# A change to a kernel

A Trainium2 kernel in raw Bass. Each change is traced through the code before it is run; then its result is given, and at the end why.

## The inputs

From the reference program:

~~~python
D_MODEL = 2048
BATCH = 1
SEQ = 512
DEPTH = 1
GRID_W = 64
CTX_LEN = 256
HEAD_DIM = 128
A_Q_HEADS = 6
A_KV_HEADS = 2
B_Q_HEADS = 6
B_KV_HEADS = 2
CONV_CH = D_MODEL - (A_Q_HEADS + B_Q_HEADS) * HEAD_DIM
CONV_WIDTH = 3
WINDOW = 128
Q_BLOCK = 128
ROPE_BASE = 10000.0
ROPE_PAIRS = HEAD_DIM // 4
NORM_EPS = 1e-6
NEG_INF = -1e30
ATTN_SCALE = HEAD_DIM ** -0.5
FFN_HIDDEN = ((8 * D_MODEL + 3 * 256 - 1) // (3 * 256)) * 256
KV_W_A = A_KV_HEADS * HEAD_DIM
KV_W_B = B_KV_HEADS * HEAD_DIM
OFF_AK = 0
OFF_AV = OFF_AK + KV_W_A
OFF_BK = OFF_AV + KV_W_A
OFF_BV = OFF_BK + KV_W_B
KV_COLS = OFF_BV + KV_W_B
OFF_AQ = KV_COLS
OFF_BQ = OFF_AQ + A_Q_HEADS * HEAD_DIM
OFF_CONV = OFF_BQ + B_Q_HEADS * HEAD_DIM
IN_COLS = OFF_CONV + 3 * CONV_CH
N_MOD = 6
kernel_name = "hybrid_parallel_groups_dit_block"
_drawn_inputs = setup_inputs
def setup_inputs(seed: int = 0) -> dict:
    key = jax.random.key(seed)
    ks = jax.random.split(key, 20)
    f32 = jnp.float32
    D, F, L = D_MODEL, FFN_HIDDEN, DEPTH
    def nrm(k, shape, scale):
        return jax.random.normal(k, shape, f32) * scale
    return {
        "x": nrm(ks[0], (BATCH, SEQ, D), 1.0),
        "c": nrm(ks[1], (BATCH, D), 1.0),
        "ctx": nrm(ks[2], (BATCH, CTX_LEN, D), 1.0),
        "c_ctx": nrm(ks[3], (D,), 1.0),
        "w_ada": nrm(ks[4], (L, D, N_MOD * D), D ** -0.5),
        "b_ada": nrm(ks[5], (L, N_MOD * D), 0.01),
        "g_mix_pre": 1.0 + nrm(ks[6], (L, D), 0.02),
        "g_mix_post": 1.0 + nrm(ks[7], (L, D), 0.02),
        "g_ffn_pre": 1.0 + nrm(ks[8], (L, D), 0.02),
        "g_ffn_post": 1.0 + nrm(ks[9], (L, D), 0.02),
        "w_in": nrm(ks[10], (L, D, IN_COLS), D ** -0.5),
        "q_norm": 1.0 + nrm(ks[11], (L, HEAD_DIM), 0.02),
        "k_norm": 1.0 + nrm(ks[12], (L, HEAD_DIM), 0.02),
        "sink": nrm(ks[13], (L, B_Q_HEADS), 1.0),
        "conv_w": nrm(ks[14], (L, CONV_WIDTH, CONV_CH), CONV_WIDTH ** -0.5),
        "w_out": nrm(ks[15], (L, D, D), D ** -0.5),
        "w_gate": nrm(ks[16], (L, D, F), D ** -0.5),
        "w_up": nrm(ks[17], (L, D, F), D ** -0.5),
        "w_down": nrm(ks[18], (L, F, D), F ** -0.5),
    }
def setup_inputs(seed=0):
    import zlib
    import numpy as np
    out = dict(_drawn_inputs(seed))
    spreads = {}
    factors = {'b_ada': 3.278,
     'g_mix_pre': 3.392,
     'g_mix_post': 4.75,
     'g_ffn_pre': 4.723,
     'g_ffn_post': 58.927,
     'q_norm': 35.022,
     'k_norm': 102.883,
     'sink': 8.0}
    for name, (base, spread) in spreads.items():
        noise = np.random.default_rng([zlib.crc32(name.encode()), seed]).standard_normal(out[name].shape)
        drawn = base * np.exp(spread * noise) if base else spread * noise
        out[name] = __import__('jax').numpy.asarray(drawn.astype(out[name].dtype))
    for name, factor in factors.items():
        out[name] = (out[name] * factor).astype(out[name].dtype)
    return out
~~~

## The kernel

This version passes the check below. Parts that the changes do not touch are left out, as marked.

~~~python
from contextlib import ExitStack
import concourse.bass as bass
from concourse import mybir
ALU = mybir.AluOpType
ACT = mybir.ActivationFunctionType
AX = mybir.AxisListType
F32 = mybir.dt.float32
F32R = mybir.dt.float32r
P = 128
D = 2048
KC = D // P
SEQ = 512
CTX = 256
TOK = SEQ + CTX
NQB = SEQ // P
HEADS = 12
A_HEADS = 6
GROUP = 3
FFN = 5632
EPS = 1e-6
NEG = -1e30
SCALE = float(P) ** -0.5
UCOLS = 256
UCH = 4
UNIT = UCH * UCOLS
RING = 4
ADA0_UNITS = 64
KV_JOBS = 4
CONV_JOBS = 6
Q_JOBS = 6
IN_JOBS = KV_JOBS + CONV_JOBS + Q_JOBS
OUT_JOBS = 8
GROUPS = FFN // (4 * P)
GROUP_UNITS = 24
U_IN = ADA0_UNITS - 2
U_OUT = U_IN + 4 * IN_JOBS
U_FFN = U_OUT + 4 * OUT_JOBS
U_END = U_FFN + GROUPS * GROUP_UNITS
U_C = U_IN + 4 * KV_JOBS
U_Q = U_C + 4 * CONV_JOBS
RSQRT_STEPS = 7
ADA0_BLOCKS = (0, 2, 1, 3)
ADA0_BANK = (0, 2, 0, 4)
FIRST = ADA0_UNITS
FIRST_RING = 8
X_TURN = 22
H_SPLIT = 48
EARLY_LOAD = 40
EARLY_PIECES = (54, 56, 58, 60, 62)
ADA_ITEM = 4
LAG = 2
OUT_ORDER = (0, 3, 1, 2)
BASE = 16512
R_H = BASE
R_C = R_H + 65536
R_QKV = R_C + 32768
R_STAGE = R_QKV + 49152
R_WHI = R_STAGE + 16384
R_WLO = R_WHI + 16384
R_ACC = R_WLO + 16384
R_SMALL = R_ACC + 4096
def ring(u):
    return (u - U_IN) % RING
def first_fills(slot):
    return len(range(slot, FIRST, FIRST_RING))
def slot_in(u):
    v = u - FIRST
    return v % 2, first_fills(v % 2) + v // 2 + 1
# ... lines 69 to 76 left out
def ffn_fills(slot):
    return first_fills(slot) + ((U_FFN - FIRST) // 2 if slot < 2 else 0)
def key_window(i):
    h, n = divmod(i, NQB)
    if h < A_HEADS:
        return 0, SEQ
    lo, hi = max(n - 1, 0), min(n + 2, NQB)
    return P * lo, P * (hi - lo)
def hybrid_block(nc, a, out):
    ctx = ExitStack()
    def sb(name, shape, at, dt=F32):
        return nc.alloc_sbuf_tensor_at(name, shape, dt, offset=at)
    def sem(name):
        return ctx.enter_context(nc.semaphore(name))
    with ctx:
        PS = ctx.enter_context(nc.psum_tensor("PS", [P, 8, 512], F32))
# ... lines 93 to 100 left out
        otok = sb("otok", [P, NQB, D], R_H + 32768)
# ... lines 102 to 111 left out
        ytok = sb("ytok", [P, NQB, D], R_C)
# ... lines 113 to 118 left out
        vv = sb("vv", [P, 6, 512], R_QKV + 36864)
        ktmp = sb("ktmp", [P, 8, TOK], R_QKV)
        xtok2 = sb("xtok2", [P, NQB, D], R_QKV)
        grow = sb("grow", [P, D], R_QKV + 32768)
        h2t = sb("h2t", [P, 3, SEQ], R_QKV + 32768)
        diag = sb("diag", [P, KC, P], R_QKV + 40960)
        facc = sb("facc", [P, KC, SEQ], R_QKV)
        hidhi = sb("hidhi", [P, 4, SEQ], R_QKV + 32768, F32R)
        hidlo = sb("hidlo", [P, 4, SEQ], R_QKV + 40960, F32R)
        stage = sb("stage", [P, RING, UNIT], R_STAGE)
        early = [sb(f"early{n}", [P, UNIT], R_C + o) for n, o in enumerate((8192, 12288, 24576, 28672))]
        whi = sb("whi", [P, RING, UNIT], R_WHI, F32R)
        wlo = sb("wlo", [P, RING, UNIT], R_WLO, F32R)
# ... lines 132 to 135 left out
        def small(name, shape, dt=F32):
            n = 4
            for s in shape[1:]:
                n *= s
            t = sb(name, shape, at[0], dt)
            at[0] += (n + 31) // 32 * 32
            return t
        ident = small("ident", [P, P])
        ones = small("ones", [P, P])
# ... lines 145 to 161 left out
        tss = small("tss", [P, 3, 4, NQB])
# ... lines 163 to 168 left out
        esink = small("esink", [P, 48])
# ... lines 170 to 174 left out
        def tap(t, c):
            return colB[:, 64 + 4 * t + c:65 + 4 * t + c]
# ... lines 177 to 183 left out
        o_tok = out.rearrange("(t p) n -> p t n", p=P)
        facc_tok = facc[:, :, :].rearrange("p (c t) n -> p c t n", c=4)
# ... lines 186 to 189 left out
        x2_in = sem("x2_in")
# ... lines 191 to 204 left out
        rms = sem("rms")
# ... lines 206 to 244 left out
        g_row = sem("g_row")
        g_kept = sem("g_kept")
        y_sq = sem("y_sq")
        y_gated = sem("y_gated")
        x1_done = sem("x1_done")
        x1_sq = sem("x1_sq")
        x1_diag = sem("x1_diag")
        facc_zero = sem("facc_zero")
        h2_turned = sem("h2_turned")
        h2_t = sem("h2_t")
        h2_hi = sem("h2_hi")
        h2_lo = sem("h2_lo")
        gate_done = sem("gate_done")
# ... lines 258 to 263 left out
        f_stat = sem("f_stat")
        f_scaled = sem("f_scaled")
        f_turned = sem("f_turned")
        f_kept_act = sem("f_kept_act")
        f_kept_dve = sem("f_kept_dve")
        o_made = sem("o_made")
        stored = sem("stored")
        block = ctx.enter_context(nc.Block())
        N_FIRST = 4
        N_CONST = 4 + 1 + 2 + 4 + 3
        def first_slot(u):
            n = u % FIRST_RING
            return stage[:, n, :] if n < RING else early[n - RING][:, :]
        @block.sync
        def _(sp):
            def w_load(slot, src):
                sp.dma_start(stage[:, slot, :].rearrange("p (k n) -> p k n", k=UCH), src).then_inc(stage_in[slot], 16)
            for u in range(FIRST):
                if u >= FIRST_RING:
                    sp.wait_ge(lo_ready, u - FIRST_RING + 1)
                b, k = divmod(u, KC)
                n = 1024 * ADA0_BLOCKS[b]
                sp.dma_start(first_slot(u), v_ada[:, k, n:n + 1024]).then_inc(stage_in[u % FIRST_RING], 16)
                if u == EARLY_LOAD:
                    sp.wait_ge(xsq, 6)
                    for q in range(2):
                        sp.dma_start(kstage[:, q, :].rearrange("p (k n) -> p k n", k=UCH),
                                     v_in[:, UCH * q:UCH * q + UCH, 0:UCOLS]).then_inc(early_in, 16)
            for q in (2, 3):
                sp.wait_ge(lo_ready, FIRST - FIRST_RING + q - 1)
                w_load(q % 2, v_in[:, 4 * q:4 * q + 4, 0:UCOLS])
            for start, end, job in ((1, KV_JOBS, 1), (KV_JOBS + Q_JOBS, IN_JOBS, KV_JOBS),
                                    (KV_JOBS, KV_JOBS + Q_JOBS, KV_JOBS + CONV_JOBS)):
                with sp.Fori(start, end) as j:
                    for q in range(4):
                        sp.wait_ge(lo_ready, U_IN - 1 + q + 4 * (job - start) + 4 * j)
                        w_load(q % 2, v_in[:, 4 * q:4 * q + 4, bass.ds(j * UCOLS, UCOLS)])
            with sp.Fori(0, OUT_JOBS) as j:
                for q in range(4):
                    k = UCH * OUT_ORDER[q]
                    src = v_out[:, k:k + UCH, bass.ds(j * UCOLS, UCOLS)]
                    sp.wait_ge(lo_ready, U_OUT - 1 + q + 4 * j)
                    w_load(q % 2, src)
            sp.wait_ge(lo_ready, U_FFN)
            sp.wait_ge(ada_used, 128)
            def ffn_loads(g):
                r = 0
                for pair in range(2):
                    for w in (v_gate, v_up):
                        for q in range(4):
                            sp.wait_ge(lo_ready, U_FFN - 3 + r + GROUP_UNITS * g)
                            w_load(r % RING, w[:, 4 * q:4 * q + 4, bass.ds(512 * g + UCOLS * pair, UCOLS)])
                            r += 1
                for d in range(8):
                    sp.wait_ge(lo_ready, U_FFN - 3 + r + GROUP_UNITS * g)
                    w_load(r % RING, v_down[:, bass.ds(4 * g, 4), UCOLS * d:UCOLS * d + UCOLS])
                    r += 1
            with sp.Fori(0, GROUPS) as g:
                ffn_loads(g)
            for t in range(NQB):
                sp.wait_ge(o_made, 2 * t + 2)
                sp.dma_start(o_tok[:, t, :], otok[:, t, :]).then_inc(stored, 16)
            sp.wait_ge(stored, 16 * NQB)
        @block.gpsimd
        def _(pool):
            nc.gpsimd.memset(ones[:], 1.0).then_inc(setup, 1)
            nc.gpsimd.memset(silp[:, :].bitcast(F32), 0.0).then_inc(setup, 1)
            ld = lambda dst, src: pool.dma_start(dst, src).then_inc(const_in, 16)
            for n, name in enumerate(("g_mix_pre", "g_mix_post", "g_ffn_pre", "g_ffn_post")):
                ld(rows[16 * n:16 * n + 16, 1, :], a[name].rearrange("(r n) -> r n", n=P))
            ld(rows[64:76, 1, :], a["conv_w"].rearrange("t (c n) -> (t c) n", n=P))
            ld(rows[76:77, 1, :], a["q_norm"].rearrange("(o n) -> o n", o=1))
            ld(rows[77:78, 1, :], a["k_norm"].rearrange("(o n) -> o n", o=1))
            for r, name in ((78, "q_norm"), (79, "k_norm")):
                w = a[name].rearrange("(o a h i) -> o a h i", o=1, a=2, h=2)
                d = rows[r:r + 1, 1, :].rearrange("p (a h i) -> p a h i", a=2, h=2)
                for h in range(2):
                    ld(d[:, :, h, :], w[:, :, 1 - h, :])
            ld(cosT[:], a["rope_cos"])
            ld(sinT[:], a["rope_sin"])
            ld(sinkc[:], a["sink"].rearrange("(o h) -> o h", o=1).broadcast_to([P, A_HEADS]))
            pool.dma_start(maskl[:], a["mask_left"]).then_inc(mask_in, 16)
            pool.dma_start(maskr[:], a["mask_right"]).then_inc(mask_in, 16)
            for j in range(8):
                pool.wait_ge(h_hi, 2 * j + 1)
                nc.gpsimd.tensor_tensor(hlo[:, j, :], xT[:, j, 0:SEQ], hhi[:, j, :].bitcast(F32), ALU.subtract)\
                    .then_inc(h_lo_pool, 1)
                pool.wait_ge(h_hi, 2 * j + 2)
                nc.gpsimd.tensor_tensor(clo[:, j, :], xT[:, j, SEQ:TOK], chi[:, j, :].bitcast(F32), ALU.subtract)\
                    .then_inc(h_lo_pool, 1)
            pool.wait_ge(lo_ready, FIRST - 4)
            for k in range(KC):
                if k >= 2:
                    pool.wait_ge(ada_used, k - 1)
                pool.dma_start(stage[:, 2 + k % 2, :], v_ada[:, k, 4096:5120]).then_inc(ada_in[k % 2], 16)
            with pool.Fori(1, 8) as b:
                for k in range(KC):
                    pool.wait_ge(ada_used, k - 1 + 16 * b)
                    pool.dma_start(stage[:, 2 + k % 2, :], v_ada[:, k, bass.ds(4096 + 1024 * b, 1024)])\
                        .then_inc(ada_in[k % 2], 16)
            pool.wait_ge(x1_done, NQB)
            nc.gpsimd.memset(facc[:, :, :].rearrange("p c n -> p (c n)"), 0.0).then_inc(facc_zero, 1)
        @block.scalar
        def _(act):
            def copy_(dst, src):
                return nc.scalar.activation(dst, src, ACT.Copy)
            def split_hi(u, slot, count):
                act.wait_ge(stage_in[slot], 16 * count)
                act.wait_ge(unit_used, u - RING + 1)
                copy_(whi[:, ring(u), :], stage[:, slot, :]).then_inc(hi_ready, 1)
            def sqrt_(use, dst, src):
                act.wait_ge(rms, RSQRT_STEPS * use + 1)
                nc.scalar.activation(dst, src, ACT.Sqrt).then_inc(rms, 1)
            ld = lambda dst, src: act.dma_start(dst, src).then_inc(first_in, 16)
            ld(rows[96:112, 0, :], a["c"].rearrange("o (r n) -> (o r) n", n=P))
# ... lines 379 to 386 left out
            def keep_row(b):
                n = 512 * ADA0_BANK[b]
                act.wait_ge(unit_used, KC * b + KC)
                if b:
                    act.wait_ge(row_turned, b)
                copy_(row4[:, :], psf[0:4, n:n + 1024]).then_inc(row_kept, 1)
            def keep_x(g):
                c, t = divmod(g, 6)
                act.wait_ge(x_turned, g + 1)
                copy_(xT[:, 4 * c:4 * c + 4, P * t:P * t + P],
                      PS[:, 4 + g % 2, :].rearrange("p (c n) -> p c n", c=4)).then_inc(x_kept, 1)
            def h_upper(j):
                act.wait_ge(h_t, 2 * j + 1)
                copy_(hhi[:, j, :], xT[:, j, 0:SEQ]).then_inc(h_hi, 1)
                act.wait_ge(h_t, 2 * j + 2)
                copy_(chi[:, j, :], xT[:, j, SEQ:TOK]).then_inc(h_hi, 1)
# ... lines 403 to 433 left out
            def swap(dst, src, done):
                for s in range(4):
                    act.dma_start(dst[32 * (s ^ 1):32 * (s ^ 1) + 32], src[32 * s:32 * s + 32]).then_inc(done, 16)
# ... lines 437 to 450 left out
            def k_swap_second(b):
                act.wait_ge(bank_dve, 2 * b + 1)
                act.wait_ge(kdone, 2 * b + 1)
                swap(ktmp[:, 7, 0:SEQ], ktmp[:, 1, 0:SEQ], kswap)
            def v_job(b):
                act.wait_ge(unit_used, U_IN + 8 * b + 8)
                for t in (0, 4):
                    copy_(vv[:, t:t + 2, UCOLS * b:UCOLS * b + UCOLS],
                          PS[:, 3 + t // 2, :].rearrange("p (t n) -> p t n", t=2)).then_inc(bank_act, 1)
# ... lines 460 to 510 left out
            def exp_item(i):
                h = i // NQB
                s0 = 1024 * (i % 2)
                lo, w = key_window(i)
                act.wait_ge(nb_done, i + 1)
                if i == 2:
                    act.wait_ge(qdone, HEADS)
                if i >= 3:
                    act.wait_ge(pt_turned, i - 2)
                sc = qss[:, 3, i:i + 1] if h < A_HEADS else SCALE
                nc.scalar.activation(prob[i % 3][:, 512 - w:TOK], psf[:, s0 + 512 - w:s0 + TOK], ACT.Exp,
                                     bias=nb[:, i:i + 1], scale=sc, accum_out=rsum[:, i:i + 1]).then_inc(p_done, 1)
                if h >= A_HEADS:
                    nc.scalar.activation(esink[:, i:i + 1], sinkc[:, h - A_HEADS:h - A_HEADS + 1], ACT.Exp,
                                         bias=nb[:, i:i + 1]).then_inc(es_done, 1)
# ... lines 526 to 542 left out
            def keep_conv_hi(c):
                act.wait_ge(conv_y, c + 1)
                copy_(hhi[:, 12 + c, :], gpre[:, c, :]).then_inc(o_hi, 1)
            def keep_o_hi(h):
                act.wait_ge(o_done, h + 1)
                copy_(hhi[:, h, :], PS[:, 6 + h % 2, :]).then_inc(o_hi, 1)
            for i in range(4 * HEADS + LAG):
                if i < 4 * HEADS:
                    exp_item(i)
                if i >= LAG:
                    keep_pt(i - LAG)
                if i == 0:
                    split_hi(U_OUT + 3, *slot_in(U_OUT + 3))
                if 1 <= i < 5:
                    keep_conv_hi(i - 1)
                if i % 4 == 1 and i > 8:
                    keep_o_hi(i // 4 - 2)
            keep_o_hi(HEADS - 1)
            for t in range(NQB):
                act.dma_start(xtok2[:, t, :], a["x"][P * t:P * t + P, :]).then_inc(x2_in, 16)
            def y_squares(j):
                for t in range(NQB):
                    act.wait_ge(bank_dve, 4 + 2 * j + t // 2 + 1)
                    if j or t:
                        act.wait_ge(y_sq, NQB * j + t)
                    nc.scalar.activation(ysq[:], ytok[:, t, UCOLS * j:UCOLS * j + UCOLS], ACT.Square,
                                         accum_out=yss[:, t, j:j + 1]).then_inc(y_sq, 1)
            def keep_gate_row(c):
                act.wait_ge(g_row, c + 1)
                copy_(grow[:, 512 * c:512 * c + 512], PS[:, 6 + c % 2, :]).then_inc(g_kept, 1)
            for u in range(U_OUT + 4, U_FFN + 4):
# ... lines 574 to 576 left out
                else:
                    act.wait_ge(stage_in[u - U_FFN], 16 * (ffn_fills(u - U_FFN) + 1))
                    act.wait_ge(unit_used, e)
                    copy_(whi[:, ring(u), :], stage[:, u - U_FFN, :]).then_inc(hi_ready, 1)
                if e in (U_OUT + 3, U_OUT + 4):
                    keep_gate_row(2 * (e - U_OUT - 3))
                    keep_gate_row(2 * (e - U_OUT - 3) + 1)
                if (e - U_OUT) % 4 == 0:
                    y_squares((e - U_OUT) // 4 - 1)
            sqrt_(4, tss[:, 0, 2, :], tss[:, 0, 1, :])
            for t in range(NQB):
                act.wait_ge(x1_done, t + 1)
                if t:
                    act.wait_ge(x1_sq, t)
                nc.scalar.activation(junk[:], ytok[:, t, :], ACT.Square, accum_out=tss[:, 1, 0, t:t + 1])\
                    .then_inc(x1_sq, 1)
            sqrt_(5, tss[:, 1, 2, :], tss[:, 1, 1, :])
            for j in range(KC):
                act.wait_ge(h2_turned, j + 1)
                if j >= 3:
                    act.wait_ge(h2_lo, j - 2)
                nc.scalar.activation(h2t[:, j % 3, :], PS[:, 4 + j % 2, :], ACT.Identity, bias=modc[:, 48 + j:49 + j],
                                     scale=gain[:, 3, j:j + 1]).then_inc(h2_t, 1)
                act.wait_ge(h2_t, j + 1)
                copy_(hhi[:, j, :], h2t[:, j % 3, :]).then_inc(h2_hi, 1)
# ... lines 602 to 611 left out
            def keep_f(c):
                act.wait_ge(f_turned, c + 1)
                for t in range(2):
                    copy_(facc_tok[:, c, t, :], PS[:, 4 + t, :]).then_inc(f_kept_act, 1)
            def ffn(g, last):
                for r in range(GROUP_UNITS):
                    def silu(half):
                        act.wait_ge(unit_used, U_FFN + 1 + r + GROUP_UNITS * g)
                        act.wait_ge(hid_lo, 4 * g + 2 * half)
                        for s in range(2):
                            nc.scalar.activation(sg[:, s, :], PS[:, s, :], ACT.Silu).then_inc(gate_done, 1)
                    def upper(half):
                        for s in range(2):
                            act.wait_ge(hid_done, 4 * g + 2 * half + s + 1)
                            copy_(hidhi[:, 2 * half + s, :], sg[:, s, :]).then_inc(hid_hi, 1)
                    if r in (3, 11):
                        silu(r // 8)
                    if r in (7, 15):
                        upper(r // 8)
                    if last and r >= 16:
                        squares(r - 16)
                        if r in (18, 20, 22):
                            keep_f(r // 2 - 9)
                    if not (last and r >= GROUP_UNITS - RING):
                        act.wait_ge(stage_in[r % RING], 16 * (ffn_fills(r % RING) + r // RING + 2) + 96 * g)
                        act.wait_ge(unit_used, U_FFN + 1 + r + GROUP_UNITS * g)
                        copy_(whi[:, r % RING, :], stage[:, r % RING, :]).then_inc(hi_ready, 1)
            with act.Fori(0, GROUPS - 1) as g:
                ffn(g, False)
            ffn(GROUPS - 1, True)
            sqrt_(6, tss[:, 2, 2, :], tss[:, 2, 1, :])
        @block.vector
        def _(dve):
            own = [0]
            def mark(ins):
                own[0] += 1
                ins.then_inc(dchain, 1)
                return own[0]
            def link(ins):
                dve.wait_ge(dchain, mark(ins))
            def split_lo(u, slot):
                dve.wait_ge(hi_ready, u + 1)
                nc.vector.tensor_tensor(wlo[:, ring(u), :], stage[:, slot, :], whi[:, ring(u), :].bitcast(F32),
                                        ALU.subtract).then_inc(lo_ready, 1)
            def rsqrt_head(use, dst, sums, n):
                nc.vector.tensor_scalar(dst, sums, 1.0 / n, EPS, ALU.mult, ALU.add).then_inc(rms, 1)
            def rsqrt_tail(use, mean, root, tmp):
                n = RSQRT_STEPS * use + 2
                steps = (
                    lambda: nc.vector.reciprocal(root, root),
                    lambda: nc.vector.tensor_tensor(tmp, root, root, ALU.mult),
                    lambda: nc.vector.tensor_tensor(tmp, tmp, mean, ALU.mult),
                    lambda: nc.vector.tensor_scalar(tmp, tmp, -0.5, 1.5, ALU.mult, ALU.add),
                    lambda: nc.vector.tensor_tensor(root, root, tmp, ALU.mult),
                )
                for step in steps:
                    dve.wait_ge(rms, n)
                    step().then_inc(rms, 1)
                    n += 1
                dve.wait_ge(rms, n)
# ... lines 672 to 681 left out
            def split_first(u):
                dve.wait_ge(hi_ready, u + 1)
                nc.vector.tensor_tensor(wlo[:, ring(u), :], first_slot(u), whi[:, ring(u), :].bitcast(F32),
                                        ALU.subtract).then_inc(lo_ready, 1)
# ... lines 686 to 700 left out
            def h_full(j):
                dve.wait_ge(x_kept, 6 * (j // 4) + 6)
                dve.wait_ge(mods, 4 * (j // 8) + 4)
                nc.vector.tensor_scalar(xT[:, j, 0:SEQ], xT[:, j, 0:SEQ], gain[:, 0, j:j + 1], modc[:, j:j + 1],
                                        ALU.mult, ALU.add).then_inc(h_t, 1)
                nc.vector.tensor_scalar(xT[:, j, SEQ:TOK], xT[:, j, SEQ:TOK], gain[:, 1, j:j + 1],
                                        modx[:, j:j + 1], ALU.mult, ALU.add).then_inc(h_t, 1)
# ... lines 708 to 763 left out
            def mod_block(b, sums=PS[:, 6, 0:8]):
                dve.wait_ge(ada_sum, b + 1)
                nc.vector.tensor_tensor(modc[:, 32 + 8 * b:40 + 8 * b], sums,
                                        bA[:, 32 + 8 * b:40 + 8 * b], ALU.add).then_inc(mod_add, 1)
            def k_job(b):
                dve.wait_ge(unit_used, U_IN + 8 * b + 4)
                nc.vector.tensor_copy(ktmp[:, 1, 0:SEQ], PS[:, 1, :]).then_inc(bank_dve, 1)
            def k_mean(s):
                dve.wait_ge(kstat, s + 1)
                rsqrt_head(1 + s, ktmp[:, 4, :], psf[:, 3072:3072 + TOK], P)
# ... lines 774 to 792 left out
            def v_job(b):
                dve.wait_ge(unit_used, U_IN + 8 * b + 8)
                nc.vector.tensor_copy(vv[:, 2:4, UCOLS * b:UCOLS * b + UCOLS],
                                      PS[:, 4, :].rearrange("p (t n) -> p t n", t=2)).then_inc(bank_dve, 1)
# ... lines 797 to 809 left out
            def z_job(j):
                for s in range(2):
                    c = 2 * (j - 4) + s
                    dve.wait_ge(bank_act, 8 + 2 * j + s + 1)
                    z = zpad[:, c, 1:SEQ + 1]
                    nc.vector.tensor_tensor(z, z, gpre[:, c, :], ALU.mult).then_inc(zdone, 1)
# ... lines 816 to 917 left out
            def keep_o_lo(h):
                dve.wait_ge(o_hi, 4 + h + 1)
                nc.vector.tensor_tensor(hlo[:, h, :], PS[:, 6 + h % 2, :], hhi[:, h, :].bitcast(F32), ALU.subtract)\
                    .then_inc(o_lo, 1)
            def keep_conv_lo(c):
                dve.wait_ge(o_hi, c + 1)
                dve.wait_ge(conv_y, c + 1)
                nc.vector.tensor_tensor(hlo[:, 12 + c, :], gpre[:, c, :], hhi[:, 12 + c, :].bitcast(F32),
                                        ALU.subtract).then_inc(o_lo, 1)
            for i in range(4 * HEADS + 1):
# ... lines 928 to 933 left out
                    keep_conv_lo(i - 2)
                if ADA_ITEM <= i < ADA_ITEM + KC:
                    ada_step()
                if i == ADA_ITEM + KC + 1:
                    dve.wait_ge(ada_kept, 1)
                    mod_block(5, adac[:])
                if i % 4 == 2 and i > 8:
                    keep_o_lo(i // 4 - 2)
            keep_o_lo(HEADS - 2)
            keep_o_lo(HEADS - 1)
            def gate_diag():
                dve.wait_ge(mod_add, 2)
                nc.vector.tensor_tensor(gain[:, 2, :], modc[:, 32:48], g_mix_post, ALU.mult).then_inc(mods, 1)
# ... lines 947 to 951 left out
            def y_job(j):
                dve.wait_ge(unit_used, U_OUT + 4 * j + 4)
                for s in range(2):
                    nc.vector.tensor_copy(ytok[:, 2 * s:2 * s + 2, UCOLS * j:UCOLS * j + UCOLS],
                                          PS[:, 2 * (j % 3) + s, :].rearrange("p (t n) -> p t n", t=2))\
                        .then_inc(bank_dve, 1)
            def y_gate(j):
                dve.wait_ge(y_sq, NQB * j + NQB)
                dve.wait_ge(g_kept, j // 2 + 1)
                y = ytok[:, :, UCOLS * j:UCOLS * j + UCOLS]
                g = grow[:, UCOLS * j:UCOLS * j + UCOLS].unsqueeze(1).broadcast_to([P, NQB, UCOLS])
                nc.vector.tensor_tensor(y, y, g, ALU.mult).then_inc(y_gated, 1)
# ... lines 964 to 973 left out
                    mod_block(7)
                split_lo(u, slot_in(u)[0] if u < U_FFN else u - U_FFN)
            dve.wait_ge(mod_add, 8)
            nc.vector.scalar_tensor_tensor(gain[:, 3, :], modc[:, 64:80], 1.0, g_ffn_pre, ALU.add, ALU.mult)\
                .then_inc(mods, 1)
            nc.vector.tensor_tensor(gain[:, 4, :], modc[:, 80:96], g_ffn_post, ALU.mult).then_inc(mods, 1)
            y_gate(OUT_JOBS - 1)
            link(nc.vector.tensor_reduce(tss[:, 0, 0, :], yss[:, :, :], AX.X, ALU.add))
            rsqrt_head(4, tss[:, 0, 1, :], tss[:, 0, 0, :], D)
            rsqrt_tail(4, tss[:, 0, 1, :], tss[:, 0, 2, :], tss[:, 0, 3, :])
            dve.wait_ge(y_gated, OUT_JOBS)
            dve.wait_ge(x2_in, 16 * NQB)
            for t in range(NQB):
                nc.vector.scalar_tensor_tensor(ytok[:, t, :], ytok[:, t, :], tss[:, 0, 2, t:t + 1], xtok2[:, t, :],
                                               ALU.mult, ALU.add).then_inc(x1_done, 1)
            dve.wait_ge(x1_sq, NQB)
            rsqrt_head(5, tss[:, 1, 1, :], tss[:, 1, 0, :], D)
            rsqrt_tail(5, tss[:, 1, 1, :], tss[:, 1, 2, :], tss[:, 1, 3, :])
            for t in range(NQB):
                nc.vector.tensor_scalar(diag[:, t, :], ident[:], tss[:, 1, 2, t:t + 1], None, ALU.mult)\
                    .then_inc(x1_diag, 1)
            for j in range(KC):
                dve.wait_ge(h2_hi, j + 1)
                nc.vector.tensor_tensor(hlo[:, j, :], h2t[:, j % 3, :], hhi[:, j, :].bitcast(F32), ALU.subtract)\
                    .then_inc(h2_lo, 1)
            dve.wait_ge(facc_zero, 1)
            def f_sums(d):
                for s in range(2):
                    n = 2 * d + s
                    dve.wait_ge(f_sq, n + 1)
                    if n == 0:
                        nc.vector.tensor_copy(fsum[:], tsq[:, 0, :]).then_inc(f_sqsum, 1)
                    else:
                        dve.wait_ge(f_sqsum, n)
                        nc.vector.tensor_tensor(fsum[:], fsum[:], tsq[:, s, :], ALU.add)\
                            .then_inc(f_sqsum, 1)
            def keep_f(c):
                dve.wait_ge(f_turned, c + 1)
                for t in (2, 3):
                    nc.vector.tensor_copy(facc_tok[:, c, t, :], PS[:, 4 + t, :]).then_inc(f_kept_dve, 1)
            def ffn(g, last):
                for r in range(GROUP_UNITS):
                    if r in (7, 15):
                        half = r // 8
                        dve.wait_ge(unit_used, U_FFN + 1 + r + GROUP_UNITS * g)
                        for s in range(2):
                            dve.wait_ge(gate_done, 4 * g + 2 * half + s + 1)
                            nc.vector.tensor_tensor(sg[:, s, :], PS[:, 2 + s, :], sg[:, s, :], ALU.mult)\
                                .then_inc(hid_done, 1)
                        for s in range(2):
                            dve.wait_ge(hid_hi, 4 * g + 2 * half + s + 1)
                            nc.vector.tensor_tensor(hidlo[:, 2 * half + s, :], sg[:, s, :],
                                                    hidhi[:, 2 * half + s, :].bitcast(F32), ALU.subtract)\
                                .then_inc(hid_lo, 1)
                    if r >= 16:
                        d = r - 16
                        dve.wait_ge(unit_used, U_FFN + 1 + r + GROUP_UNITS * g)
                        for s in range(2):
                            y = facc[:, 2 * d + s, :]
                            nc.vector.tensor_tensor(y, PS[:, 2 * (d % 2) + s, :], y, ALU.add)\
                                .then_inc(facc_done, 1)
                        if last and d:
                            f_sums(d - 1)
                        if last and d in (2, 4, 6):
                            keep_f(d // 2 - 1)
                    if not (last and r >= GROUP_UNITS - RING):
                        dve.wait_ge(hi_ready, U_FFN + RING + 1 + r + GROUP_UNITS * g)
                        nc.vector.tensor_tensor(wlo[:, r % RING, :], stage[:, r % RING, :],
                                                whi[:, r % RING, :].bitcast(F32), ALU.subtract).then_inc(lo_ready, 1)
# ... lines 1043 to 1045 left out
            f_sums(7)
            dve.wait_ge(f_stat, 1)
            rsqrt_head(6, tss[:, 2, 1, :], PS[:, 0, 0:NQB], D)
            rsqrt_tail(6, tss[:, 2, 1, :], tss[:, 2, 2, :], tss[:, 2, 3, :])
            dve.wait_ge(f_kept_act, 6)
            dve.wait_ge(f_kept_dve, 6)
            dve.wait_ge(f_turned, 4)
            for t in range(NQB):
                r1 = tss[:, 2, 2, t:t + 1]
                x1 = ytok[:, t, :]
                nc.vector.scalar_tensor_tensor(otok[:, t, 0:1536].rearrange("p (c n) -> p c n", c=3),
                                               facc_tok[:, 0:3, t, :], r1,
                                               x1[:, 0:1536].rearrange("p (c n) -> p c n", c=3),
                                               ALU.mult, ALU.add).then_inc(o_made, 1)
                nc.vector.scalar_tensor_tensor(otok[:, t, 1536:D], PS[:, 4 + t, :], r1, x1[:, 1536:D],
                                               ALU.mult, ALU.add).then_inc(o_made, 1)
        @block.tensor
        def _(pe):
            mm = nc.tensor.matmul
            def three(dst, w, x, start, stop):
                (w_hi, w_lo), (x_hi, x_lo) = w, x
                mm(dst, w_hi, x_hi, start=start, stop=False)
                mm(dst, w_hi, x_lo, start=False, stop=False)
                return mm(dst, w_lo, x_hi, start=False, stop=stop)
            def wt(slot, k, s):
                n = slot * UNIT + k * UCOLS + s * P
                return (whi[:, :, :].rearrange("p r n -> p (r n)")[:, n:n + P],
                        wlo[:, :, :].rearrange("p r n -> p (r n)")[:, n:n + P])
            pe.wait_ge(first_in, 16 * N_FIRST)
            nc.tensor.transpose(PS[:, 7, 0:128], rows[:, 0, :], ident[:]).then_inc(rows_turned, 1)
            def turn_rows(b):
                pe.wait_ge(row_kept, b + 1)
# ... lines 1078 to 1102 left out
            def k_unit(b, q, first):
                u = U_IN + 8 * b + q
                pe.wait_ge(lo_ready, u + 1)
                for i in range(UCH):
                    last = k_chunk(UCH * q + i, lambda s: wt(ring(u), i, s), first)
                last.then_inc(unit_used, 1)
# ... lines 1109 to 1113 left out
                def w(s):
                    n = UCOLS * i + P * s
                    return khi[:, q, n:n + P], klo[:, q, n:n + P]
# ... lines 1117 to 1148 left out
            def ada_reduce(b, bank=6, col=0):
                pe.wait_ge(ada_used, 16 * b + 16)
                pe.wait_ge(mod_add, b)
                for q in range(8):
                    last = mm(PS[:, bank, col + q:col + q + 1], acc[:, P * q:P * q + P], ones[:, 0:1], start=True, stop=True)
                last.then_inc(ada_sum, 1)
            def k_sum(s):
                pe.wait_ge(ksq, s + 1)
                if s:
                    pe.wait_ge(rms, RSQRT_STEPS + 1)
                mm(PS[:, 6, :], ones[:], ktmp[:, 2 + s, 0:SEQ], start=True, stop=True)
                mm(PS[:, 7, 0:CTX], ones[:], ktmp[:, 2 + s, SEQ:TOK], start=True, stop=True).then_inc(kstat, 1)
# ... lines 1161 to 1181 left out
            def banks_empty(n_act, n_dve):
                pe.wait_ge(bank_act, n_act)
                pe.wait_ge(bank_dve, n_dve)
# ... lines 1185 to 1226 left out
            def scores(i):
                h, n = divmod(i, NQB)
                kv = h // GROUP
                lo, w = key_window(i)
                if n == 0:
                    pe.wait_ge(qdone, h + 1)
                if i >= 2:
                    pe.wait_ge(p_done, i - 1)
                s0 = 1024 * (i % 2)
                qb = qT[:, h, P * n:P * n + P]
                mm(psf[:, s0 + 512 - w:s0 + 512], qb, kT[:, kv, lo:lo + w], start=True, stop=True)
                mm(psf[:, s0 + 512:s0 + TOK], qb, kT[:, kv, SEQ:TOK], start=True, stop=True).then_inc(s_done, 1)
# ... lines 1239 to 1253 left out
            def values(h, keys):
                kv = h // GROUP
                if 4 in keys:
                    pe.wait_ge(pt_kept, 4 * h + 4)
                    if h == 0:
                        pe.wait_ge(mod_add, 5)
                    if h >= 2:
                        pe.wait_ge(o_lo, 4 + h - 1)
                o = PS[:, 6 + h % 2, :]
                for k in keys:
                    every = h < A_HEADS or k >= 4
                    q0, q1 = (0, SEQ) if every else (P * max(k - 1, 0), P * min(k + 2, NQB))
                    last = mm(o[:, q0:q1], vv[:, k, P * kv:P * kv + P], pt[:, h % 2, k, q0:q1], start=(k == 4),
                              stop=(k == 3))
                if 3 in keys:
                    last.then_inc(o_done, 1)
            def out_unit(banks, q):
# ... lines 1271 to 1278 left out
                last.then_inc(unit_used, 1)
            def first_out_unit(q, chunks):
                pe.wait_ge(lo_ready, U_OUT + 1 + q)
                pe.wait_ge(o_lo, chunks)
                out_unit(0, q)
            def gate_row(c):
                pe.wait_ge(g_diag, c + 1)
                if c >= 2:
                    pe.wait_ge(g_kept, c - 1)
                for i in range(4):
                    last = mm(PS[:, 6 + c % 2, P * i:P * i + P], ones[:], diag[:, 4 * c + i, :], start=True, stop=True)
                last.then_inc(g_row, 1)
            for i in range(4 * HEADS + LAG):
                if i < 4 * HEADS:
                    scores(i)
                if i >= 6 and i % 4 != 1:
                    h, part = divmod(i - 6, 4)
                    values(h, ((4, 5), (0, 1), (2, 3))[part])
                if i == 4 * HEADS + 1:
                    pe.wait_ge(p_done, 4 * HEADS)
                    first_out_unit(0, 4 + 4)
                if i >= LAG:
                    turn(i - LAG)
            first_out_unit(1, 4 + 4)
            values(HEADS - 1, (4, 5, 0, 1, 2, 3))
            first_out_unit(2, 4 + 8)
            gate_row(0)
            gate_row(1)
            first_out_unit(3, 4 + HEADS)
            gate_row(2)
            gate_row(3)
            pe.wait_ge(g_kept, 4)
            pe.wait_ge(pt_kept, 4 * HEADS)
            with pe.Fori(0, 2) as i3:
                for r in range(3):
# ... lines 1314 to 1320 left out
            for q in range(4):
                pe.wait_ge(lo_ready, U_FFN - 3 + q)
                out_unit(2, q)
            def turn_x1(j):
                if j >= 2:
                    pe.wait_ge(h2_t, j - 1)
                for t in range(NQB):
                    last = mm(PS[:, 4 + j % 2, P * t:P * t + P], ytok[:, t, P * j:P * j + P], diag[:, t, :],
                              start=True, stop=True)
                last.then_inc(h2_turned, 1)
            def h2_chunk(j):
                if j + 2 < KC:
                    turn_x1(j + 2)
                pe.wait_ge(h2_lo, j + 1)
            pe.wait_ge(x1_diag, NQB)
            turn_x1(0)
            turn_x1(1)
            def turn_f(c):
                pe.wait_ge(f_scaled, 4 * c + 4)
                if c:
                    pe.wait_ge(f_kept_act, 2 * c)
                    pe.wait_ge(f_kept_dve, 2 * c)
                for t in range(NQB):
                    for i in range(4):
                        last = nc.tensor.transpose(PS[:, 4 + t, P * i:P * i + P],
                                                   facc[:, 4 * c + i, P * t:P * t + P], ident[:])
                last.then_inc(f_turned, 1)
            def ffn(g, first=False, last=False):
                r = 0
                for job in range(4):
                    if job < 2:
                        if not first:
                            pe.wait_ge(facc_done, 16 * g - 2 + 2 * job)
                    elif job == 2:
                        pe.wait_ge(gate_done, 2 + 4 * g)
                    else:
                        pe.wait_ge(hid_done, 2 + 4 * g)
                    for q in range(4):
                        pe.wait_ge(lo_ready, U_FFN + 1 + r + GROUP_UNITS * g)
                        product(2 * (job % 2), r % RING, q, q == 0, q == 3, (hhi, hlo),
                                h2_chunk if first and job == 0 else None).then_inc(unit_used, 1)
                        r += 1
                for d in range(8):
                    if d == 0:
                        pe.wait_ge(gate_done, 4 + 4 * g)
                    elif d >= 2:
                        pe.wait_ge(facc_done, 2 * (d - 1) + 16 * g)
                    pe.wait_ge(lo_ready, U_FFN + 1 + r + GROUP_UNITS * g)
                    product(2 * (d % 2), r % RING, 0, True, True, (hidhi, hidlo),
                            (lambda i: pe.wait_ge(hid_lo, 1 + i + 4 * g)) if d == 0 else None).then_inc(unit_used, 1)
                    r += 1
                    if last and d in (2, 4, 6):
                        turn_f(d // 2 - 1)
            pe.wait_ge(bank_dve, 4 + 2 * OUT_JOBS)
            ffn(0, first=True)
            with pe.Fori(1, GROUPS - 1) as g:
                ffn(g)
            ffn(GROUPS - 1, last=True)
            turn_f(3)
            pe.wait_ge(f_sqsum, KC)
            for t in range(NQB):
                last = mm(PS[:, 0, t:t + 1], fsum[:, P * t:P * t + P], ones[:, 0:1], start=True, stop=True)
            last.then_inc(f_stat, 1)
def shape_constants():
    import numpy as np
    grid_w, pairs = 64, P // 4
    inv = np.power(10000.0, -np.arange(pairs) / pairs).astype(np.float32)
    t = np.arange(SEQ)
    place = (t // grid_w, t % grid_w)
    cos, sin = np.zeros((P, SEQ), np.float32), np.zeros((P, SEQ), np.float32)
    for p in range(P):
        axis, half, i = p // 64, (p // 32) % 2, p % 32
        angle = place[axis].astype(np.float32) * inv[i]
        cos[p] = np.cos(angle.astype(np.float64))
        sin[p] = np.sin(angle.astype(np.float64)) * (1 if half else -1)
    q, k = np.arange(P)[:, None], np.arange(P)[None, :]
    return {
        "ident": np.eye(P, dtype=np.float32), "rope_cos": cos, "rope_sin": sin,
        "mask_left": np.where(k >= q, 0, NEG).astype(np.float32),
        "mask_right": np.where(k <= q, 0, NEG).astype(np.float32),
    }
_INS = ["x", "c", "ctx", "c_ctx", "w_ada", "b_ada", "g_mix_pre", "g_mix_post", "g_ffn_pre", "g_ffn_post",
        "w_in", "q_norm", "k_norm", "sink", "conv_w", "w_out", "w_gate", "w_up", "w_down"]
def kernel(**inputs):
# ... lines 1405 to 1411 left out
    for name, v in given.items():
        arrays[f"in_{name}"] = v
        ap = nc.dram_tensor(f"in_{name}", v.shape, mybir.dt.from_np(v.dtype), kind="ExternalInput").ap()
# ... lines 1415 to 1417 left out
    out = nc.dram_tensor("out", (1, SEQ, D), F32, kind="ExternalOutput").ap()
# ... lines 1419 to 1422 left out
~~~

## The check

Each version is built for the chip and then run in the instruction-level simulator with its race detector on. The run must end, and the outputs must be finite and agree with the reference within bounds. A version can fail by a data race, a semaphore race, a deadlock, NaN or inf, wrong values, a read of memory that it has not written, or a refusal by the build. The simulator fills memory that was never written with NaN and refuses most reads of bytes that still belong to an earlier tile.

## Change 1, to the kernel above

~~~diff
--- before.py
+++ after.py
@@ -122,6 +122,7 @@
         grow = sb("grow", [P, D], R_QKV + 32768)
         h2t = sb("h2t", [P, 3, SEQ], R_QKV + 32768)
         diag = sb("diag", [P, KC, P], R_QKV + 40960)
+        xh = sb("xh", [P, NQB, D], R_QKV)
         facc = sb("facc", [P, KC, SEQ], R_QKV)
         hidhi = sb("hidhi", [P, 4, SEQ], R_QKV + 32768, F32R)
         hidlo = sb("hidlo", [P, 4, SEQ], R_QKV + 40960, F32R)
@@ -248,7 +249,9 @@
         y_gated = sem("y_gated")
         x1_done = sem("x1_done")
         x1_sq = sem("x1_sq")
-        x1_diag = sem("x1_diag")
+        x1_pool = sem("x1_pool")
+        xh_act = sem("xh_act")
+        xh_dve = sem("xh_dve")
         facc_zero = sem("facc_zero")
         h2_turned = sem("h2_turned")
         h2_t = sem("h2_t")
@@ -267,6 +270,8 @@
         f_kept_act = sem("f_kept_act")
         f_kept_dve = sem("f_kept_dve")
         o_made = sem("o_made")
+        o_pool = sem("o_pool")
+        table = sem("table")
         stored = sem("stored")
         block = ctx.enter_context(nc.Block())
         N_FIRST = 4
@@ -321,9 +326,13 @@
             with sp.Fori(0, GROUPS) as g:
                 ffn_loads(g)
             for t in range(NQB):
-                sp.wait_ge(o_made, 2 * t + 2)
-                sp.dma_start(o_tok[:, t, :], otok[:, t, :]).then_inc(stored, 16)
-            sp.wait_ge(stored, 16 * NQB)
+                for part, (n, end) in enumerate(((0, 1536), (1536, D))):
+                    if t < 3 or part:
+                        sp.wait_ge(o_made, 2 * t + part + (t < 3))
+                    else:
+                        sp.wait_ge(o_pool, 1)
+                    sp.dma_start(o_tok[:, t, n:end], otok[:, t, n:end]).then_inc(stored, 16)
+            sp.wait_ge(stored, 32 * NQB)
         @block.gpsimd
         def _(pool):
             nc.gpsimd.memset(ones[:], 1.0).then_inc(setup, 1)
@@ -361,8 +370,19 @@
                     pool.wait_ge(ada_used, k - 1 + 16 * b)
                     pool.dma_start(stage[:, 2 + k % 2, :], v_ada[:, k, bass.ds(4096 + 1024 * b, 1024)])\
                         .then_inc(ada_in[k % 2], 16)
-            pool.wait_ge(x1_done, NQB)
+            pool.wait_ge(x2_in, 16 * NQB)
+            pool.wait_ge(rms, RSQRT_STEPS * 5)
+            nc.gpsimd.scalar_tensor_tensor(ytok[:, 3, :], ytok[:, 3, :], tss[:, 0, 2, 3:4], xtok2[:, 3, :],
+                                           ALU.mult, ALU.add).then_inc(x1_pool, 1)
+            pool.wait_ge(h2_turned, KC)
             nc.gpsimd.memset(facc[:, :, :].rearrange("p c n -> p (c n)"), 0.0).then_inc(facc_zero, 1)
+            pool.wait_ge(f_kept_act, 6)
+            pool.wait_ge(f_kept_dve, 6)
+            pool.wait_ge(rms, RSQRT_STEPS * 7)
+            nc.gpsimd.scalar_tensor_tensor(otok[:, 3, 0:1536].rearrange("p (c n) -> p c n", c=3),
+                                           facc_tok[:, 0:3, 3, :], tss[:, 2, 2, 3:4],
+                                           ytok[:, 3, 0:1536].rearrange("p (c n) -> p c n", c=3),
+                                           ALU.mult, ALU.add).then_inc(o_pool, 1)
         @block.scalar
         def _(act):
             def copy_(dst, src):
@@ -581,16 +601,23 @@
                 if e in (U_OUT + 3, U_OUT + 4):
                     keep_gate_row(2 * (e - U_OUT - 3))
                     keep_gate_row(2 * (e - U_OUT - 3) + 1)
+                if e == U_FFN:
+                    nc.scalar.activation(esink[:, 0:1], ones[:, 0:1], ACT.Sqrt).then_inc(table, 1)
                 if (e - U_OUT) % 4 == 0:
                     y_squares((e - U_OUT) // 4 - 1)
             sqrt_(4, tss[:, 0, 2, :], tss[:, 0, 1, :])
             for t in range(NQB):
-                act.wait_ge(x1_done, t + 1)
+                if t < 3:
+                    act.wait_ge(x1_done, t + 1)
+                else:
+                    act.wait_ge(x1_pool, 1)
                 if t:
                     act.wait_ge(x1_sq, t)
                 nc.scalar.activation(junk[:], ytok[:, t, :], ACT.Square, accum_out=tss[:, 1, 0, t:t + 1])\
                     .then_inc(x1_sq, 1)
             sqrt_(5, tss[:, 1, 2, :], tss[:, 1, 1, :])
+            act.wait_ge(rms, RSQRT_STEPS * 6)
+            nc.scalar.activation(xh[:, 3, :], ytok[:, 3, :], ACT.Copy, scale=tss[:, 1, 2, 3:4]).then_inc(xh_act, 1)
             for j in range(KC):
                 act.wait_ge(h2_turned, j + 1)
                 if j >= 3:
@@ -977,26 +1004,26 @@
             nc.vector.scalar_tensor_tensor(gain[:, 3, :], modc[:, 64:80], 1.0, g_ffn_pre, ALU.add, ALU.mult)\
                 .then_inc(mods, 1)
             nc.vector.tensor_tensor(gain[:, 4, :], modc[:, 80:96], g_ffn_post, ALU.mult).then_inc(mods, 1)
-            y_gate(OUT_JOBS - 1)
+            dve.wait_ge(y_sq, NQB * OUT_JOBS)
             link(nc.vector.tensor_reduce(tss[:, 0, 0, :], yss[:, :, :], AX.X, ALU.add))
             rsqrt_head(4, tss[:, 0, 1, :], tss[:, 0, 0, :], D)
+            y_gate(OUT_JOBS - 1)
             rsqrt_tail(4, tss[:, 0, 1, :], tss[:, 0, 2, :], tss[:, 0, 3, :])
             dve.wait_ge(y_gated, OUT_JOBS)
             dve.wait_ge(x2_in, 16 * NQB)
-            for t in range(NQB):
+            for t in range(3):
                 nc.vector.scalar_tensor_tensor(ytok[:, t, :], ytok[:, t, :], tss[:, 0, 2, t:t + 1], xtok2[:, t, :],
                                                ALU.mult, ALU.add).then_inc(x1_done, 1)
             dve.wait_ge(x1_sq, NQB)
             rsqrt_head(5, tss[:, 1, 1, :], tss[:, 1, 0, :], D)
             rsqrt_tail(5, tss[:, 1, 1, :], tss[:, 1, 2, :], tss[:, 1, 3, :])
-            for t in range(NQB):
-                nc.vector.tensor_scalar(diag[:, t, :], ident[:], tss[:, 1, 2, t:t + 1], None, ALU.mult)\
-                    .then_inc(x1_diag, 1)
+            for t in range(3):
+                nc.vector.tensor_scalar(xh[:, t, :], ytok[:, t, :], tss[:, 1, 2, t:t + 1], None, ALU.mult)\
+                    .then_inc(xh_dve, 1)
             for j in range(KC):
                 dve.wait_ge(h2_hi, j + 1)
                 nc.vector.tensor_tensor(hlo[:, j, :], h2t[:, j % 3, :], hhi[:, j, :].bitcast(F32), ALU.subtract)\
                     .then_inc(h2_lo, 1)
-            dve.wait_ge(facc_zero, 1)
             def f_sums(d):
                 for s in range(2):
                     n = 2 * d + s
@@ -1027,6 +1054,8 @@
                                 .then_inc(hid_lo, 1)
                     if r >= 16:
                         d = r - 16
+                        if d == 0:
+                            dve.wait_ge(facc_zero, 1)
                         dve.wait_ge(unit_used, U_FFN + 1 + r + GROUP_UNITS * g)
                         for s in range(2):
                             y = facc[:, 2 * d + s, :]
@@ -1049,14 +1078,16 @@
             rsqrt_tail(6, tss[:, 2, 1, :], tss[:, 2, 2, :], tss[:, 2, 3, :])
             dve.wait_ge(f_kept_act, 6)
             dve.wait_ge(f_kept_dve, 6)
-            dve.wait_ge(f_turned, 4)
             for t in range(NQB):
                 r1 = tss[:, 2, 2, t:t + 1]
                 x1 = ytok[:, t, :]
-                nc.vector.scalar_tensor_tensor(otok[:, t, 0:1536].rearrange("p (c n) -> p c n", c=3),
-                                               facc_tok[:, 0:3, t, :], r1,
-                                               x1[:, 0:1536].rearrange("p (c n) -> p c n", c=3),
-                                               ALU.mult, ALU.add).then_inc(o_made, 1)
+                if t < 3:
+                    nc.vector.scalar_tensor_tensor(otok[:, t, 0:1536].rearrange("p (c n) -> p c n", c=3),
+                                                   facc_tok[:, 0:3, t, :], r1,
+                                                   x1[:, 0:1536].rearrange("p (c n) -> p c n", c=3),
+                                                   ALU.mult, ALU.add).then_inc(o_made, 1)
+                if t == 0:
+                    dve.wait_ge(f_turned, 4)
                 nc.vector.scalar_tensor_tensor(otok[:, t, 1536:D], PS[:, 4 + t, :], r1, x1[:, 1536:D],
                                                ALU.mult, ALU.add).then_inc(o_made, 1)
         @block.tensor
@@ -1325,14 +1356,14 @@
                 if j >= 2:
                     pe.wait_ge(h2_t, j - 1)
                 for t in range(NQB):
-                    last = mm(PS[:, 4 + j % 2, P * t:P * t + P], ytok[:, t, P * j:P * j + P], diag[:, t, :],
-                              start=True, stop=True)
+                    last = nc.tensor.transpose(PS[:, 4 + j % 2, P * t:P * t + P], xh[:, t, P * j:P * j + P], ident[:])
                 last.then_inc(h2_turned, 1)
             def h2_chunk(j):
                 if j + 2 < KC:
                     turn_x1(j + 2)
                 pe.wait_ge(h2_lo, j + 1)
-            pe.wait_ge(x1_diag, NQB)
+            pe.wait_ge(xh_dve, 3)
+            pe.wait_ge(xh_act, 1)
             turn_x1(0)
             turn_x1(1)
             def turn_f(c):
@@ -1376,11 +1407,11 @@
             with pe.Fori(1, GROUPS - 1) as g:
                 ffn(g)
             ffn(GROUPS - 1, last=True)
-            turn_f(3)
             pe.wait_ge(f_sqsum, KC)
             for t in range(NQB):
                 last = mm(PS[:, 0, t:t + 1], fsum[:, P * t:P * t + P], ones[:, 0:1], start=True, stop=True)
             last.then_inc(f_stat, 1)
+            turn_f(3)
 def shape_constants():
     import numpy as np
     grid_w, pairs = 64, P // 4
~~~

### Trace

1. The hunks in order.
- New name `xh` at R_QKV, 32768 bytes per partition, the bytes of `xtok2`, `facc` and `ktmp`.
- Semaphores: `x1_diag` goes; `x1_pool`, `xh_act`, `xh_dve`, `o_pool`, `table` come.
- SP: eight stores (two per `t`), waits on `o_made` and `o_pool`, total `32 * NQB`.
- Pool: `scalar_tensor_tensor` on `ytok[:, 3, :]`, memset of `facc` moved behind `h2_turned`, a final `scalar_tensor_tensor` into `otok[:, 3, 0:1536]`.
- ACT: a Sqrt into `esink[:, 0:1]`; square of row block 3 waits on `x1_pool`; a scaled Copy into `xh[:, 3, :]`.
- DVE: `y_gate(7)` moved between head and tail of use 4; three STTs instead of four; `diag` scaling replaced by `xh`; `facc_zero` wait moved to `r == 16`; `f_turned` wait moved to `t == 0`; block 3's first part dropped.
- PE: `turn_x1` transposes `xh`; waits change; `turn_f(3)` goes after `f_stat`.

2. Does `xh` overwrite `xtok2` too early? Both are 4·2048·4 = 32768 bytes, so `xh[:, t]` is exactly `xtok2[:, t]`. Blocks 0..2: the DVE STTs read `xtok2` and raise `x1_done`; ACT waits `x1_done` 1, 2, 3 before its squares; DVE then has `dve.wait_ge(x1_sq, NQB)` before writing `xh`. Block 3: the Pool STT raises `x1_pool`, and ACT waits it before its square, ahead of its write of `xh[:, 3]`. All reads precede the writes, and the x1 sources of `xh` are complete too.

3. Pool's first STT reads `ytok[:, 3]`, `tss[:, 0, 2, 3:4]` and `xtok2[:, 3]`. `x2_in` reaches 64 only when all four loads have landed. Each use of `rms` counts 1 head + 1 sqrt + 5 steps = 7, so use 4 runs 29..35, and `RSQRT_STEPS * 5` = 35 is the last multiply into `root`.
Pool does not wait `y_gated`. Can `y_gate(7)` still be writing? It is issued on DVE before the tail's reciprocal. The Trainium skill's VectorE page says the next op does not start until the pipe empties, with the caveat that a same-engine read-after-write is still unsafe without a wait. This reader is another engine, and four further DVE ops, each separated by an `rms` wait, follow the reciprocal before 35 is reached. `y_gate(7)` is finished by then. Earlier `y_gate` calls are earlier still, and the `y_sq` wait puts ACT's reads of `ytok` first.

4. Moved `y_gate(7)`: it used to supply the `y_sq` wait before `tensor_reduce` over `yss`. The new `dve.wait_ge(y_sq, NQB * OUT_JOBS)` = 32 stands there instead. `rsqrt_head(4)` follows `link`, so its sums are ready. `y_gate(7)` waits `g_kept` ≥ 4, already raised by ACT. ACT's `sqrt_(4)` needs only `rms` 29; no cycle. The DVE STTs keep `dve.wait_ge(y_gated, OUT_JOBS)`.

5. Use 5: x1_sq 4 needs the Pool result, hence `rms` 36 cannot arrive before Pool's STT completes. ACT's `act.wait_ge(rms, RSQRT_STEPS * 6)` = 42 is use 5's last step. DVE's tail ends with its own wait on 42, so both engines read a finished `tss[:, 1, 2]`. Increments on `rms` form one chain, with no two competing for a wait. The Copy takes a `[P, 1]` scale pointer, which the Trainium skill's ScalarE page gives as an operand of ACTIVATE.

6. The warm-up Sqrt: `e` is compared with unit counts; the neighbouring code defining it is left out, but the passing branch `act.wait_ge(unit_used, e)` for u up to U_FFN + 3 fits e = u - 3, so `e == U_FFN` happens once. It writes `esink[:, 0:1]`. `exp_item` writes `esink[:, i]` only for h ≥ 6, so i ≥ 24; column 0 holds nothing useful. `ones` was written by the first Pool memset, and PE products with `ones` have long reached ACT through `g_row`. Nobody waits `table`, which blocks nothing.

7. PE: `xh_dve` 3 and `xh_act` 1 match three and one increments. Transpose of block t, chunk j puts feature rows against token columns at `PS[:, 4 + j % 2, P * t]`; the old product with a diagonal gave the same matrix scaled by r. All operands are F32, output 512 columns, one bank. Bank reuse keeps `h2_t >= j - 1`. Banks 4 and 5 were last drained by `y_job(5)`, before `xh_dve`. `product` and `out_unit` are partly left out, but these bank uses do not rest on them.

8. Memset of `facc`: it covers `xh`. `pool.wait_ge(h2_turned, KC)` = 16. The sixteenth turn comes in `h2_chunk(13)`, so every read of `xh` is finished. Could this hang? PE's turns depend on `h2_t`, ACT on `h2_lo` from DVE, and DVE no longer waits `facc_zero` before the FFN. DVE waits it only at `r == 16`, d = 0; by then PE has finished the first job's 16 chunks. In trip 0 the first touch of `facc` is `y = facc[:, 2 * d + s, :]` with d = 0, directly after that wait. Middle trips find it at 1 already. `hidhi` and `hidlo` lie above R_QKV + 32768, outside the memset.

9. End of PE: `f_sqsum` 16 needs `f_sums(7)`, hence `f_sq` 16 from ACT's `squares` (left out in part). The printed DVE order runs `f_sums(7)` before `f_stat`, and nothing printed there needs the fourth `f_turned`. `f_stat` writes bank 0, whose last read is the d = 6 accumulate, earlier on DVE than `f_sums(7)`. `turn_f(3)` then writes banks 4..7 behind `f_kept_act` 6 and `f_kept_dve` 6, while DVE reads bank 0: different banks.

10. Final outputs. DVE first writes `otok[:, 0, 0:1536]` from kept `facc_tok`; is the removed early `f_turned` wait missed? Chunks 0..2 need only the two `f_kept` waits, which stay. `PS[:, 4 + t]` is read only after `dve.wait_ge(f_turned, 4)` at t = 0, which holds for later t. `otok` may lie over older operands, but the third `f_turned`, behind `f_kept`, comes after the last group's gate and up products on PE.
Pool waits both `f_kept` counts and `rms` 49 = use 6 complete; it reads `facc_tok[:, 0:3, 3]`, which is `facc` rows 3, 7, 11, written by DVE's `keep_f`. `turn_f(3)` reads rows 12..15 only. Pool and DVE write disjoint columns of block 3. All Pool operands are in SBUF, never PSUM.

11. SP counts: t = 0 waits 1, 2; t = 1: 3, 4; t = 2: 5, 6; t = 3: `o_pool` 1, then 2·3 + 1 + 0 = 7. DVE makes 2·3 + 1 = 7 increments. Eight stores give 128 = 32·4.

12. No step leaves a fault. The riskiest access is Pool's in-place read of `ytok[:, 3]` without `y_gated`; it closes on `pool.wait_ge(rms, RSQRT_STEPS * 5)`, met only by DVE ops that run after `y_gate(7)`. A small remainder goes to the build's view of the Pool `scalar_tensor_tensor`, on which the Trainium skill does not say, and to the left-out lines. The forecast is that the version passes.

Verdict before the run: it passes the check (chance of passing: 83 in 100).

### Result

The version was refused by the build.

~~~text
ValueError: I-828: Engine Pool is invalid for TensorScalarPtr instruction. Must be DVE. A scalar_tensor_tensor runs only on the Vector engine (DVE), and the compiler refuses the program. Use nc.vector.scalar_tensor_tensor
  line 1450, in kernel: hybrid_block(nc, args, out[0])
  line 336, in hybrid_block: @block.gpsimd
  line 375, in _: nc.gpsimd.scalar_tensor_tensor(ytok[:, 3, :], ytok[:, 3, :], tss[:, 0, 2, 3:4], xtok2[:, 3, :],
~~~

## Trying a fix

The build refuses `nc.gpsimd.scalar_tensor_tensor` on `ytok[:, 3, :]`: this TensorScalarPtr form runs only on DVE. Change 1 introduced that Pool call. Its last Pool call, into `otok[:, 3, 0:1536]`, has the same form, and the build stopped before naming it. This repair keeps both parts on Pool without the fused form. The kernel already builds Pool `tensor_tensor`, so each call becomes a multiply by the broadcast statistic and an add. The add reads the product, so it needs a semaphore wait; `x1_pool` and `o_pool` then end at 2, and the ACT and SP waits must ask for 2. The first multiply rewrites `ytok` in place while only `rms` 35 orders it behind `y_gate(7)`, so an explicit wait on `y_gated` is added.

~~~diff
--- before.py
+++ after.py
@@ -331,5 +331,5 @@
                         sp.wait_ge(o_made, 2 * t + part + (t < 3))
                     else:
-                        sp.wait_ge(o_pool, 1)
+                        sp.wait_ge(o_pool, 2)
                     sp.dma_start(o_tok[:, t, n:end], otok[:, t, n:end]).then_inc(stored, 16)
             sp.wait_ge(stored, 32 * NQB)
@@ -372,7 +372,10 @@
                         .then_inc(ada_in[k % 2], 16)
             pool.wait_ge(x2_in, 16 * NQB)
+            pool.wait_ge(y_gated, OUT_JOBS)
             pool.wait_ge(rms, RSQRT_STEPS * 5)
-            nc.gpsimd.scalar_tensor_tensor(ytok[:, 3, :], ytok[:, 3, :], tss[:, 0, 2, 3:4], xtok2[:, 3, :],
-                                           ALU.mult, ALU.add).then_inc(x1_pool, 1)
+            nc.gpsimd.tensor_tensor(ytok[:, 3, :], ytok[:, 3, :], tss[:, 0, 2, 3:4].broadcast_to([P, D]),
+                                    ALU.mult).then_inc(x1_pool, 1)
+            pool.wait_ge(x1_pool, 1)
+            nc.gpsimd.tensor_tensor(ytok[:, 3, :], ytok[:, 3, :], xtok2[:, 3, :], ALU.add).then_inc(x1_pool, 1)
             pool.wait_ge(h2_turned, KC)
             nc.gpsimd.memset(facc[:, :, :].rearrange("p c n -> p (c n)"), 0.0).then_inc(facc_zero, 1)
@@ -380,8 +383,11 @@
             pool.wait_ge(f_kept_dve, 6)
             pool.wait_ge(rms, RSQRT_STEPS * 7)
-            nc.gpsimd.scalar_tensor_tensor(otok[:, 3, 0:1536].rearrange("p (c n) -> p c n", c=3),
-                                           facc_tok[:, 0:3, 3, :], tss[:, 2, 2, 3:4],
-                                           ytok[:, 3, 0:1536].rearrange("p (c n) -> p c n", c=3),
-                                           ALU.mult, ALU.add).then_inc(o_pool, 1)
+            nc.gpsimd.tensor_tensor(otok[:, 3, 0:1536].rearrange("p (c n) -> p c n", c=3),
+                                    facc_tok[:, 0:3, 3, :],
+                                    tss[:, 2, 2, 3:4].unsqueeze(1).broadcast_to([P, 3, 512]),
+                                    ALU.mult).then_inc(o_pool, 1)
+            pool.wait_ge(o_pool, 1)
+            nc.gpsimd.tensor_tensor(otok[:, 3, 0:1536], otok[:, 3, 0:1536], ytok[:, 3, 0:1536], ALU.add)\
+                .then_inc(o_pool, 1)
         @block.scalar
         def _(act):
@@ -611,5 +617,5 @@
                     act.wait_ge(x1_done, t + 1)
                 else:
-                    act.wait_ge(x1_pool, 1)
+                    act.wait_ge(x1_pool, 2)
                 if t:
                     act.wait_ge(x1_sq, t)
~~~

Both forbidden calls are gone, and the four replacements use an operation that the kernel already runs on Pool. Each product is finished before its add, and ACT and SP wait for the final count of 2. `y_gated` reaches 8 without any Pool result, so its wait closes no cycle. The new risks are the broadcast of a `[P, 1]` operand and a fault elsewhere in the change that the refusal hid, perhaps resting on left-out lines; both look small. Chance of passing: 84 in 100.

The patched version passed the check.

The pass confirms that two Pool `tensor_tensor` calls build and compute each residual; the patched version was not run on a chip. The patch cures the fault and keeps both parts on Pool, giving up the fused form. No run tested the `y_gated` wait alone, so its need is unproven. The forecast's "without any Pool result" is false: `gate_row` multiplies by `ones`, which Pool sets. The true condition is that no later Pool result is needed.

## Why change 1 failed

The opcode and the engine decide the case together: a `scalar_tensor_tensor` may be issued on the Vector engine alone. The rule comes from the build's message, and operand memories, shapes and semaphore counts play no part in it. Before the change every printed `scalar_tensor_tensor` was on `nc.vector`, and Pool's printed arithmetic was the plain `tensor_tensor` for `hlo` and `clo`, which kept these lines clear of the rule.

On a chip. The build refuses this version, so no program exists and nothing reaches a chip.

The trace in hindsight. Steps 3, 10 and 12 went wrong. Step 3 took "Pool's first STT" as an instruction that could issue and tested only its waits. Step 10 checked the memory, "All Pool operands are in SBUF, never PSUM", and left unasked whether Pool may run that opcode. Step 12 noticed the gap, "the build's view of the Pool `scalar_tensor_tensor`", but weighed it as a small remainder although the whole verdict hung on it, so its "No step leaves a fault" and its forecast of a pass are false.

The printed code gave a warning. Pool's printed compute instructions were `memset` and `tensor_tensor`, so the change introduced a pairing of engine and opcode with no precedent there. That alone does not prove a refusal, but it made the two calls the riskiest new lines, rather than the in-place read of `ytok[:, 3]`. The patched version passed with these counts of the trace unchanged: `rms` 35, 42 and 49, seven `o_made` increments, 128 on `stored`.

To carry over. When a change moves an instruction to another engine, check first that this engine accepts the opcode, before any waits or overlaps: `scalar_tensor_tensor` is refused on every engine but the Vector engine, while the plain `tensor_tensor` multiplies and adds in SBUF of this patch build on Pool.
